# A change to a kernel

A Trainium2 kernel in Tile for eight cores. Each change is traced through the code before it is run; then its result is given, and at the end why.

## The inputs

From the reference program:

~~~python
D_MODEL = 1024
BATCH = 1
SEQ = 256
DEPTH = 1
CONV_DIM = 512
CONV_WIDTH = 31
CONV_GROUPS = 8
N_HEADS = 8
HEAD_DIM = 64
ATTN_DIM = N_HEADS * HEAD_DIM
Q_BLOCK = 128
N_EXPERTS = 64
TOP_K = 8
N_GROUPS = 8
TOPK_GROUPS = 4
EXPERT_DIM = 256
SHARED_DIM = 256
ROUTED_SCALE = 2.5
TOKEN_CHUNK_MAX = 1024
EPS = 1e-6
OFF_CONV = 0
OFF_Q = OFF_CONV + 2 * CONV_DIM
OFF_K = OFF_Q + ATTN_DIM
OFF_V = OFF_K + ATTN_DIM
OFF_F = OFF_V + ATTN_DIM
OFF_GC = OFF_F + N_HEADS
OFF_GA = OFF_GC + D_MODEL
IN_COLS = OFF_GA + D_MODEL
kernel_name = "hybrid_conformer_fox_moe_block"
_drawn_inputs = setup_float32
def setup_float32(seed: int = 0) -> dict:
    key = jax.random.key(0)
    ks = jax.random.split(key, 24)
    L, D = DEPTH, D_MODEL
    f32 = jnp.float32
    def nrm(k, shape, scale):
        return jax.random.normal(k, shape, f32) * scale
    return {
        "x": nrm(ks[0], (BATCH, SEQ, D), 1.0),
        "c": nrm(ks[1], (BATCH, D), 1.0),
        "w_ada": nrm(ks[2], (L, D, 6 * D), 0.1 * D ** -0.5),
        "b_ada": nrm(ks[3], (L, 6 * D), 0.02),
        "norm1_g": 1.0 + nrm(ks[4], (L, D), 0.02),
        "w_in": nrm(ks[5], (L, D, IN_COLS), D ** -0.5),
        "w_dw": nrm(ks[6], (L, CONV_WIDTH, CONV_DIM), CONV_WIDTH ** -0.5),
        "b_dw": nrm(ks[7], (L, CONV_DIM), 0.02),
        "conv_gn_g": 1.0 + nrm(ks[8], (L, CONV_DIM), 0.02),
        "conv_gn_b": nrm(ks[9], (L, CONV_DIM), 0.02),
        "w_conv_out": nrm(ks[10], (L, CONV_DIM, D), CONV_DIM ** -0.5),
        "q_norm_g": 1.0 + nrm(ks[11], (L, HEAD_DIM), 0.02),
        "k_norm_g": 1.0 + nrm(ks[12], (L, HEAD_DIM), 0.02),
        "b_forget": 2.0 + nrm(ks[13], (L, N_HEADS), 0.1),
        "w_attn_out": nrm(ks[14], (L, ATTN_DIM, D), ATTN_DIM ** -0.5),
        "w_out": nrm(ks[15], (L, D, D), D ** -0.5),
        "norm2_g": 1.0 + nrm(ks[16], (L, D), 0.02),
        "w_router": nrm(ks[17], (L, D, N_EXPERTS), D ** -0.5),
        "router_bias": nrm(ks[18], (L, N_EXPERTS), 0.01),
        "w_experts_gate_up": nrm(ks[19], (L, N_EXPERTS, D, 2 * EXPERT_DIM), D ** -0.5),
        "w_experts_down": nrm(ks[20], (L, N_EXPERTS, EXPERT_DIM, D), EXPERT_DIM ** -0.5),
        "w_shared_gate_up": nrm(ks[21], (L, D, 2 * SHARED_DIM), D ** -0.5),
        "w_shared_down": nrm(ks[22], (L, SHARED_DIM, D), SHARED_DIM ** -0.5),
    }
def setup_float32(seed=0):
    import zlib
    import numpy as np
    out = dict(_drawn_inputs(seed))
    spreads = {}
    factors = {'b_ada': 3.036,
     'norm1_g': 8.0,
     'w_dw': 2.863,
     'b_dw': 8.0,
     'conv_gn_g': 8.0,
     'conv_gn_b': 8.0,
     'q_norm_g': 8.0,
     'k_norm_g': 8.0,
     'b_forget': 8.0,
     'w_attn_out': 3.801,
     'norm2_g': 8.0,
     'router_bias': 6.606}
    for name, (base, spread) in spreads.items():
        noise = np.random.default_rng([zlib.crc32(name.encode()), seed]).standard_normal(out[name].shape)
        drawn = base * np.exp(spread * noise) if base else spread * noise
        out[name] = __import__('jax').numpy.asarray(drawn.astype(out[name].dtype))
    for name, factor in factors.items():
        out[name] = (out[name] * factor).astype(out[name].dtype)
    return out
def setup_inputs():
    return {k: jnp.asarray(v).astype(jnp.bfloat16) for k, v in setup_float32(0).items()}
~~~

## The kernel

This version passes the check below. Parts that the changes do not touch are left out, as marked.

~~~python
from concourse import bass, mybir
FP = mybir.dt.float32
BF = mybir.dt.bfloat16
AF = mybir.ActivationFunctionType
OP = mybir.AluOpType
AX = mybir.AxisListType
D = 1024
T = 256
KT = 8
OFF_Q, OFF_K, OFF_V, OFF_F, OFF_GC, OFF_GA = 1024, 1536, 2048, 2560, 2568, 3592
GROUPS = [list(range(8))]
EPS = 1e-6
def input_shard_spec():
    ax = ("core_a", "core_b", "hbm")
    return {
        "w_ada": (None, None, ax),
        "w_experts_gate_up": (None, ax, None, None),
        "w_experts_down": (None, ax, None, None),
    }
def kernel(tc, ins, outs):
    nc = tc.nc
    V, S, G, PE, SY = nc.vector, nc.scalar, nc.gpsimd, nc.tensor, nc.sync
# ... lines 23 to 25 left out
    with ExitStack() as st:
# ... lines 27 to 30 left out
        r3 = st.enter_context(tc.sbuf_pool(name="r3", bufs=1))
        xch = st.enter_context(tc.sbuf_pool(name="xch", bufs=1))
        S.preload_act_table_set("natural_log_exp_and_others")
        cvec = cst.tile([8, 128], BF, name="cvec")
        SY.dma_start(out=cvec[:], in_=ins["c"][0, :].rearrange("(r p) -> r p", p=128))
        xin = r1.tile([128, 2, D], BF, name="xin", offset=21536)
        vec = cst.tile([64, 128], BF, name="vec")
        for t in range(2):
            SY.dma_start(out=xin[:, t], in_=ins["x"][0, t * 128 : (t + 1) * 128, :])
        wada = r1.tile([128, KT, 768], BF, name="wada", offset=0)
# ... lines 41 to 46 left out
        dw = cst.tile([31, 2, 64], BF, name="dw")
        bdw = cst.tile([1, 64], BF, name="bdw")
        gnv = cst.tile([128, 2], BF, name="gnv")
        qkg = cst.tile([64, 2], BF, name="qkg")
        bfg = cst.tile([128, 1], BF, name="bfg")
        xown = cst.tile([32, D], BF, name="xown")
        win = r1.tile([128, KT, 193], BF, name="win", offset=12288)
        win2 = r1.tile([128, KT, 384], BF, name="win2", offset=15392)
# ... lines 55 to 60 left out
        def load_win(i):
            pos, off, n = sections[i]
            dst = win[:, :, pos : pos + n] if i < 4 else win2[:, :, pos - 193 : pos - 193 + n]
            SY.dma_start(out=dst, in_=winv[:, :, bass.ds(pid * n + off, n)])
        for i in range(4):
            load_win(i)
        modl = xch.tile([128, 6], FP, name="modl")
        moda = xch.tile([128, 8, 6], FP, name="moda")
        gc_s, ga_s = [xch.tile([128, 8, 32], FP, name=f"g{i}_s") for i in "ca"]
        gc_r, ga_r = [xch.tile([128, 8, 32], FP, name=f"g{i}_r") for i in "ca"]
        u_s = xch.tile([128, 8, 64], BF, name="u_s")
        u_r = xch.tile([128, 8, 64], BF, name="u_r")
        o_s = xch.tile([128, 8, 64], BF, name="o_s")
        o_r = xch.tile([128, 8, 64], BF, name="o_r")
        h_s = xch.tile([128, 256], BF, name="h_s")
        h_r = xch.tile([128, 8, 256], BF, name="h_r")
        cw_s = xch.tile([64, 32], BF, name="cw_s")
        cw_r = xch.tile([8, 8, 32], BF, name="cw_r")
        parts = ((0, 4), (4, 6), (6, 8))
        y_r = [xch.tile([128, 8, 32 * (b - a)], BF, name=f"y_r{i}") for i, (a, b) in enumerate(parts)]
        f_s = [xch.tile([32, 128 * (b - a)], BF, name=f"f_s{i}") for i, (a, b) in enumerate(parts)]
        f_all = xch.tile([128, 8, 256], BF, name="f_all")
# ... lines 83 to 89 left out
        )
        def send(i, dst, src, **kw):
            inc = cc.remote_dma_broadcast_einops(dst, src, remote_sem=cc.sems[i], **kw)
            cc.wait_inc(cc.sems[i], inc, acquire=[dst])
        def rsqrt(dst, src, scale, n, pool):
            p = src.shape[0]
            ln = pool.tile([p, n], FP, name="ln", bufs=2)
            S.activation(ln[:], src, AF.Ln, bias=eps[:p], scale=scale)
            S.activation(dst, ln[:], AF.Exp, scale=-0.5)
        w1 = st.enter_context(tc.sbuf_pool(name="w1", bufs=1))
        p1 = st.enter_context(tc.psum_pool(name="p1", bufs=1))
        def ps(shape, dt=FP):
            return p1.tile(shape, dt, name="ps", bufs=8)
        idf = cst.tile([128, 128], FP, name="idf")
        G.memset(idf[:], 0.0)
        G.affine_select(out=idf[:], in_=idf[:], compare_op=OP.not_equal, fill=1.0, base=0, pattern=[[-1, 128]], channel_multiplier=1)
        idb = cst.tile([128, 128], BF, name="idb")
        V.tensor_copy(idb[:], idf[:])
        onf = cst.tile([128, 128], FP, name="onf")
        G.memset(onf[:], 1.0)
        onb = cst.tile([2, 128], BF, name="onb")
        G.memset(onb[:], 1.0)
        eps = cst.tile([128, 1], FP, name="eps")
        G.memset(eps[:], EPS)
        ntri = cst.tile([128, 256], BF, name="ntri")
        G.memset(ntri[:], -1.0)
        G.affine_select(out=ntri[:], in_=ntri[:], compare_op=OP.is_ge, fill=0.0, base=0, pattern=[[1, 256]], channel_multiplier=-1)
        msk = cst.tile([128, 128], BF, name="msk")
        G.memset(msk[:], 0.0)
        G.affine_select(out=msk[:], in_=msk[:], compare_op=OP.is_ge, fill=-1e30, base=0, pattern=[[-1, 128]], channel_multiplier=1)
        us = cst.tile([128, 286], BF, name="us")
        G.memset(us[:, 0:30], 0.0)
        st.enter_context(tc.manual_schedule())
        zz = cst.tile([128, 512], BF, name="zz")
# ... lines 124 to 126 left out
        G.dma_start(out=xown[:], in_=ins["x"][0, bass.ds(pid * 32, 32), :])
        def warm(n):
            w_ = ps([128, 512])
            for _ in range(n):
                PE.matmul(w_[:], lhsT=zz[:, 0:128], rhs=zz[:], start=True, stop=True)
        def gate(ap):
            G.memset(ap, 0.0)
        cps = ps([128, 8], BF)
        PE.transpose(cps[:], cvec[:], idb[:8, :8])
        cT = w1.tile([128, 8], FP, name="cT")
        V.tensor_copy(cT[:], cps[:])
        ec = w1.tile([128, 8], FP, name="ec")
        S.activation(ec[:], cT[:], AF.Exp, scale=-1.0)
        V.tensor_scalar(out=ec[:], in0=ec[:], scalar1=1.0, scalar2=None, op0=OP.add)
        V.reciprocal(ec[:], ec[:])
        sc = w1.tile([128, 8], FP, name="sc")
        V.tensor_tensor(out=sc[:], in0=cT[:], in1=ec[:], op=OP.mult)
        schl = w1.tile([128, 8, 2], BF, name="schl")
        V.tensor_copy(schl[:, :, 0], sc[:])
        V.tensor_tensor(out=schl[:, :, 1], in0=sc[:], in1=schl[:, :, 0], op=OP.subtract)
        ssx = w1.tile([128, 2], FP, name="ssx")
        xnT = r2.tile([128, KT, T], FP, name="xnT", offset=0)
        sqx = r2.tile([128, 2, D], FP, name="sqx", offset=8192)
# ... lines 150 to 154 left out
        V.scalar_tensor_tensor(out=sqx[:, 1, :], in0=xin[:, 1, :], scalar=1.0, in1=xin[:, 1, :], op0=OP.mult, op1=OP.mult, accum_out=ssx[:, 1:2])
        rsx = w1.tile([128, 2], FP, name="rsx")
        rsqrt(rsx[:], ssx[:], 1.0 / D, 2, w1)
        rsxb = w1.tile([128, 2, 128], FP, name="eg")
        V.tensor_copy(rsxb[:], rsx[:].unsqueeze(2).to_broadcast([128, 2, 128]))
        mps = ps([128, 6, 2])
        def modulate(k0):
            for k in range(k0, k0 + 2):
                for i in range(6):
                    PE.matmul(mps[:, i, :], lhsT=wada[:, k, i * 128 : (i + 1) * 128], rhs=schl[:, k, :], start=(k == 0 and i == 0), stop=(k == KT - 1), skip_group_check=True)
# ... lines 165 to 172 left out
        rbs = w1.tile([128, T], FP, name="u32")
        S.copy(rbs[:], rbp[:])
        def normed(k2):
            V.tensor_tensor(out=xnT[:, 2 * k2 : 2 * k2 + 2, :], in0=xT[k2 // 2][:, 2 * (k2 % 2) : 2 * (k2 % 2) + 2, :], in1=rbs[:].unsqueeze(1).to_broadcast([128, 2, T]), op=OP.mult)
# ... lines 177 to 181 left out
        V.tensor_reduce(out=modl[:], in_=mps[:], axis=AX.X, op=OP.add)
# ... lines 183 to 193 left out
        wc = r3.tile([128, 4, D], BF, name="wc", offset=0)
# ... lines 195 to 198 left out
        wa = r3.tile([128, 4, D], BF, name="wa", offset=8192)
        SY.dma_start(out=wa[:], in_=ins["w_attn_out"][0].rearrange("(r p) n -> p r n", p=128))
        wo = r3.tile([128, KT, D], BF, name="wo", offset=16384)
        for i in range(2):
            SY.dma_start(out=wo[:, 4 * i : 4 * i + 4], in_=ins["w_out"][0].rearrange("(k p) n -> p k n", p=128)[:, 4 * i : 4 * i + 4])
        wr = cst.tile([128, KT, 64], BF, name="wr")
        SY.dma_start(out=wr[:], in_=ins["w_router"][0].rearrange("(k p) n -> p k n", p=128))
        rb = cst.tile([32, 64], BF, name="rb")
        SY.dma_start(out=rb[:], in_=ins["router_bias"][0:1, :].partition_broadcast(32))
        wsg = wts.tile([128, KT, 512], BF, name="wsg")
        wsgv = ins["w_shared_gate_up"][0].rearrange("(k p) n -> p k n", p=128)
        wsd = wts.tile([128, 2, D], BF, name="wsd")
        wg, wd = [None] * 8, [None] * 8
        late_g = {5: (r2, 0), 6: (r1, 0), 7: (r1, 8192)}
        late_d = {4: (r2, 12288), 5: (r2, 8192), 6: (r1, 16384), 7: (r1, 20480)}
        def load_half(e, i):
            SY.dma_start(out=wd[e][:, i], in_=ins["w_experts_down"][0, e, i * 128 : i * 128 + 128, :])
        def load_expert(e, which, gated=False, halves=False):
            late = (late_g, late_d)[which]
            shape = ([128, KT, 512], [128, 2, D])[which]
            nm = f"w{'gd'[which]}{e}"
            if e in late:
                a = late[e][0].tile(shape, BF, name=nm, offset=late[e][1])
            else:
                a = wts.tile(shape, BF, name=nm)
            if gated:
                gate(a[0:1, 0, 0:1])
            src = ins[("w_experts_gate_up", "w_experts_down")[which]][0, e]
            (wg, wd)[which][e] = a
            if not halves:
                SY.dma_start(out=a[:], in_=src.rearrange("(k p) n -> p k n", p=128))
# ... lines 230 to 232 left out
        vT = cst.tile([128, 64], FP, name="vT")
        V.tensor_copy(vT[:], vps[:])
        id2 = w1.tile([128, 64], FP, name="id2")
        V.tensor_tensor(out=id2[:], in0=idf[:, 0:64], in1=idf[:, 64:128], op=OP.add)
        dg = w1.tile([128, 32, 64], BF, name="dg")
        mod = cst.tile([128, 48], FP, name="mod")
        V.tensor_tensor(out=mod[:], in0=moda[:].rearrange("p r f -> p (r f)"), in1=vT[:, 0:48], op=OP.add)
        a1 = cst.tile([128, 8], FP, name="a1")
        V.scalar_tensor_tensor(out=a1[:], in0=mod[:, 8:16], scalar=1.0, in1=vT[:, 48:56], op0=OP.add, op1=OP.mult)
        shl = w1.tile([128, 8, 2], BF, name="shl")
        V.tensor_copy(shl[:, :, 0], mod[:, 0:8])
        V.tensor_tensor(out=shl[:, :, 1], in0=mod[:, 0:8], in1=shl[:, :, 0], op=OP.subtract)
        swp = ps([2, 193])
        hh = r2.tile([128, KT, T], BF, name="hh", offset=8192)
        hl = r2.tile([128, KT, T], BF, name="hl", offset=12288)
# ... lines 248 to 254 left out
        def projq(k):
            for t in range(2):
                for j, hx in enumerate((hh, hl)):
                    PE.matmul(q_[:, t, :], lhsT=hx[:, k, t * 128 : (t + 1) * 128], rhs=win[:, k, 0:193], start=(k == 0 and j == 0 and t == 0), stop=False, skip_group_check=True)
        def projT(p_, c0, ks):
            for k in ks:
                for j, hx in enumerate((hh, hl)):
                    PE.matmul(p_[:], lhsT=win2[:, k, c0 - 193 : c0 - 65], rhs=hx[:, k, :], start=(k == 0 and j == 0), stop=(k == KT - 1 and j == 1))
        ag, gc, ga = ps([128, T]), ps([128, T]), ps([128, T])
        bps0, bps = ps([128, 1, 2]), ps([128, 2, 2])
        def bias(i):
            for k in range(KT):
                PE.matmul(bps[:, i - 1, :] if i else bps0[:, 0, :], lhsT=win2[:, k, 128 * i : 128 * i + 128], rhs=shl[:, k, :], start=(k == 0), stop=(k == KT - 1))
# ... lines 268 to 277 left out
        wdw = w1.tile([128, 31], FP, name="wdw")
        V.tensor_copy(wdw[:], wtp[:])
        G.tensor_tensor(out=dg[:, 0:31], in0=id2[:].unsqueeze(1).to_broadcast([128, 31, 64]), in1=wdw[:].unsqueeze(2).to_broadcast([128, 31, 64]), op=OP.mult)
        sws = w1.tile([2, 2, 193], BF, name="sws")
        S.copy(sws[:, 0, :], swp[:])
        V.tensor_tensor(out=sws[:, 1, :], in0=swp[:], in1=sws[:, 0, :], op=OP.subtract)
# ... lines 284 to 287 left out
        xoT = cst.tile([128, KT, 32], FP, name="xoT")
        S.copy(xoT[:], xo_ps[:])
        projT(ag, 193, range(8))
        sqj = w1.tile([128, 2, 128], FP, name="sqj")
        S.activation(sqj[:], q_[:, :, 0:128], AF.Square)
        bia3 = w1.tile([128, 3], FP, name="bia3")
        V.tensor_reduce(out=bia3[:, 0:1], in_=bps0[:], axis=AX.X, op=OP.add)
        nbia = w1.tile([128, 1], FP, name="nbia")
        V.tensor_scalar(out=nbia[:], in0=bia3[:, 0:1], scalar1=-1.0, scalar2=None, op0=OP.mult)
        bf32 = w1.tile([128, 1], FP, name="bf32")
        V.tensor_copy(bf32[:], bfg[:])
        fl = w1.tile([128, 2], FP, name="fl")
        V.tensor_scalar(out=fl[:], in0=q_[:, :, 192], scalar1=bf32[:], scalar2=None, op0=OP.add)
        fa = w1.tile([128, 2], FP, name="fa")
        V.scalar_tensor_tensor(out=fa[:], in0=fl[:], scalar=-1.0, in1=fl[:], op0=OP.mult, op1=OP.min)
        ssq = w1.tile([128, 4], FP, name="ssq")
        V.tensor_reduce(out=ssq[:], in_=sqj[:].rearrange("p t (j d) -> p (t j) d", j=2), axis=AX.X, op=OP.add)
        fe = w1.tile([128, 2], FP, name="fe")
        S.activation(fe[:], fa[:], AF.Exp)
        S.activation(fe[:], fe[:], AF.Ln, bias=onf[:, 0:1])
        rsq = w1.tile([128, 4], FP, name="rsq")
        rsqrt(rsq[:], ssq[:], 1.0 / 64, 4, w1)
        lf = w1.tile([128, 2], FP, name="lf")
        V.scalar_tensor_tensor(out=lf[:], in0=fl[:], scalar=0.0, in1=fe[:], op0=OP.min, op1=OP.subtract)
        qkn = w1.tile([128, 2, 2, 64], FP, name="qkn")
        V.tensor_tensor(out=qkn[:], in0=q_[:, :, 0:128].rearrange("p t (j d) -> p t j d", j=2), in1=rsq[:].rearrange("p (t j) -> p t j", t=2).unsqueeze(3).to_broadcast([128, 2, 2, 64]), op=OP.mult)
        gqk = w1.tile([64, 2], FP, name="gqk")
        V.tensor_copy(gqk[:], qkg[:])
        gg = w1.tile([64, 1], FP, name="gg")
        V.scalar_tensor_tensor(out=gg[:], in0=gqk[:, 0:1], scalar=0.125, in1=gqk[:, 1:2], op0=OP.mult, op1=OP.mult)
        eg = w1.tile([64, T], FP, name="eg")
        S.activation(eg[:], ag[64:128, :], AF.Exp, bias=nbia[64:128, :], scale=-1.0)
        lfl = w1.tile([128, 2, 2], BF, name="lfl")
        V.tensor_copy(lfl[:, :, 0], lf[:])
        V.tensor_tensor(out=lfl[:, :, 1], in0=lf[:], in1=lfl[:, :, 0], op=OP.subtract)
        lfb = w1.tile([128, 2, 2, 128], BF, name="lfb")
# ... lines 324 to 330 left out
        qkh = w1.tile([64, 2, T], BF, name="qkh")
        qkl = w1.tile([64, 2, T], BF, name="qkl")
        V.tensor_scalar(out=eg[:], in0=eg[:], scalar1=1e18, scalar2=None, op0=OP.min)
# ... lines 334 to 337 left out
        V.scalar_tensor_tensor(out=qkl[:, 0, :], in0=qkT[:, 0, :], scalar=gg[:], in1=qkh[:, 0, :], op0=OP.mult, op1=OP.subtract)
        u32 = w1.tile([64, T], FP, name="u32")
        V.scalar_tensor_tensor(out=u32[:], in0=ag[0:64, :], scalar=bia3[0:64, 0:1], in1=eg[:], op0=OP.add, op1=OP.mult)
        V.tensor_tensor(out=qkl[:, 1, :], in0=qkT[:, 1, :], in1=qkh[:, 1, :], op=OP.subtract)
        S.copy(us[0:64, 30:], u32[:])
        V.tensor_tensor(out=us[64:128, 30:], in0=u32[:], in1=us[0:64, 30:], op=OP.subtract)
        vhl = w1.tile([128, 2, 2, 2, 64], BF, name="vhl")
        vb = q_[:, :, 128:192].unsqueeze(2).to_broadcast([128, 2, 2, 64])
        S.copy(vhl[:, :, 0], vb)
        prb = w1.tile([128, 2, T], FP, name="prb")
        mx = w1.tile([128, 2], FP, name="mx")
        sm = w1.tile([128, 2], FP, name="sm")
        ri = w1.tile([128, 2], FP, name="ri")
# ... lines 351 to 369 left out
        mv = w1.tile([128, 2, 2], FP, name="mv")
        rg = w1.tile([128, 2], FP, name="rg")
        cvs = [None, None]
        ey = w1.tile([128, 2, 128], FP, name="ey")
        y32 = w1.tile([128, 2, 128], FP, name="y32")
        def conv(t):
            cv = cvs[t] = ps([128, 64])
            PE.matmul(cv[:], lhsT=onb[0:1, :], rhs=bdw[:], start=True, stop=False)
            for k in range(31):
                PE.matmul(cv[:], lhsT=us[:, t * 128 + k : t * 128 + k + 128], rhs=dg[:, k, :], start=False, stop=(k == 30))
        def norm_stats(t):
            bs = w1.tile([128, 6], FP, name="bs", bufs=2)
            V.bn_stats(out=bs[:], in_=cvs[t][:])
            V.bn_aggr(out=mv[:, t, :], in_=bs[:])
            rsqrt(rg[:, t : t + 1], mv[:, t, 1:2], 1.0, 1, w1)
        def norm_apply(t):
            cn = w1.tile([128, 2, 64], FP, name="cn", bufs=2)
            V.tensor_scalar(out=cn[:], in0=cvs[t][:].unsqueeze(1).to_broadcast([128, 2, 64]), scalar1=mv[:, t, 0:1], scalar2=rg[:, t : t + 1], op0=OP.subtract, op1=OP.mult)
            return cn
        yT = ps([128, 2, 128])
        def turn(t, cn):
            PE.transpose(yT[:, t, :], cn[:].rearrange("p a b -> p (a b)"), idf[:])
        A2A = dict(rearrange="R p S f -> S p R f")
        conv(0)
        gnf = w1.tile([128, 4], FP, name="gnf")
        V.tensor_copy(gnf[:, 0:2], gnv[:])
        V.tensor_scalar(out=gnf[:, 2:4], in0=gnv[:], scalar1=-1.0, scalar2=None, op0=OP.mult)
        V.tensor_tensor(out=vhl[:, :, 1], in0=vb, in1=vhl[:, :, 0], op=OP.subtract)
        conv(1)
        norm_stats(0)
        def normalize(t):
            n = 128 * (t + 1)
            V.reciprocal(ri[:, t : t + 1], sm[:, t : t + 1])
            V.tensor_scalar(out=prb[:, t, :n], in0=prb[:, t, :n], scalar1=ri[:, t : t + 1], scalar2=None, op0=OP.mult)
        def silu_e(t):
            S.activation(ey[:, t], yT[:, t], AF.Exp, bias=gnf[:, 3:4], scale=gnf[:, 2:3])
        def silu_v(t):
            V.tensor_scalar(out=ey[:, t], in0=ey[:, t], scalar1=1e18, scalar2=None, op0=OP.min)
            V.tensor_scalar(out=y32[:, t], in0=yT[:, t], scalar1=gnf[:, 0:1], scalar2=gnf[:, 1:2], op0=OP.mult, op1=OP.add)
        def silu_s(t):
            S.activation(ey[:, t], ey[:, t], AF.Ln, bias=onf[:, 0:1])
            S.activation(ey[:, t], ey[:, t], AF.Exp, scale=-1.0)
        def u_hi(t):
            V.tensor_tensor(out=y32[:, t], in0=y32[:, t], in1=ey[:, t], op=OP.mult)
            S.copy(u_s[:, 4 * t : 4 * t + 4, 0:32], y32[:, t].rearrange("p (s f) -> p s f", s=4))
        def u_lo(t, eng):
            eng.tensor_tensor(out=u_s[:, 4 * t : 4 * t + 4, 32:64], in0=y32[:, t].rearrange("p (s f) -> p s f", s=4), in1=u_s[:, 4 * t : 4 * t + 4, 0:32], op=OP.subtract)
# ... lines 417 to 428 left out
        pth = w1.tile([128, 3, 128], BF, name="pth")
        ptl = w1.tile([128, 3, 128], BF, name="ptl")
        S.copy(pth[:], ptp[:])
        V.tensor_tensor(out=ptl[:], in0=ptp[:], in1=pth[:], op=OP.subtract)
        projT(gc, 321, range(5, 8))
        bias(2)
        V.tensor_reduce(out=bia3[:, 1:3], in_=bps[:], axis=AX.X, op=OP.add)
        V.tensor_scalar(out=gc_s[:], in0=gc[:].rearrange("p (s f) -> p s f", s=8), scalar1=bia3[:, 1:2], scalar2=-40.0, op0=OP.add, op1=OP.max)
# ... lines 437 to 440 left out
        V.tensor_scalar(out=ey[:, 1], in0=ey[:, 1], scalar1=1e18, scalar2=None, op0=OP.min)
# ... lines 442 to 451 left out
        V.tensor_scalar(out=y32[:, 1], in0=yT[:, 1], scalar1=gnf[:, 0:1], scalar2=gnf[:, 1:2], op0=OP.mult, op1=OP.add)
        V.tensor_tensor(out=o_s[:, :, 32:64], in0=ov, in1=o_s[:, :, 0:32], op=OP.subtract)
# ... lines 454 to 466 left out
        def pairs(src, nm):
            c_ = w1.tile([128, 4, 64], BF, name=nm)
            v_ = src[:].rearrange("p (i j) f -> p i j f", j=2)
            V.tensor_copy(c_[0:64], v_[0:64, :, 0, :])
            V.tensor_copy(c_[64:128], v_[64:128, :, 1, :])
            return c_
        def sigm(src, nm):
            s_ = w1.tile([128, 8, 32], FP, name=nm)
            S.activation(s_[:], src[:], AF.Exp, scale=-1.0)
            S.activation(s_[:], s_[:], AF.Ln, bias=onf[:, 0:1])
            S.activation(s_[:], s_[:], AF.Exp, scale=-1.0)
            return s_
        def yproj(w_, src):
            p_ = [ps([128, 4, 64]) for _ in range(2)]
            for nt in range(8):
                for r in range(4):
                    PE.matmul(p_[nt // 4][:, nt % 4, :], lhsT=w_[:, r, nt * 128 : (nt + 1) * 128], rhs=src[:, r, :], start=(r == 0), stop=(r == 3))
            return p_
        def half(t, h):
            return t[:, 4 * h : 4 * h + 4]
        def fold(dst, p_, h):
            V.tensor_reduce(out=half(dst, h), in_=p_[h][:].rearrange("p k (j t) -> p k t j", j=2), axis=AX.X, op=OP.add)
        def tt(dst, x_, y_, op, h, eng=None):
            (eng or V).tensor_tensor(out=half(dst, h), in0=half(x_, h), in1=half(y_, h), op=op)
        def bk(ap):
            return ap.unsqueeze(2).to_broadcast([128, KT, 32])
        warm(3)
        oc = pairs(o_r, "oc_")
        V.tensor_scalar(out=ga_s[:], in0=ga[:].rearrange("p (s f) -> p s f", s=8), scalar1=bia3[:, 2:3], scalar2=-40.0, op0=OP.add, op1=OP.max)
# ... lines 496 to 498 left out
        uc = pairs(u_r, "uc_")
        pc = yproj(wc, uc)
        sga = sigm(ga_r, "u32")
        ya = w1.tile([128, KT, 32], FP, name="sqj")
        yc = w1.tile([128, KT, 32], FP, name="qkn")
        mg = w1.tile([128, KT, 64], BF, name="qkh")
# ... lines 505 to 510 left out
        def mg_hi(h):
            S.copy(half(mg, h)[:, :, 0:32], half(yc, h))
        def mg_lo(h):
            V.tensor_tensor(out=half(mg, h)[:, :, 32:64], in0=half(yc, h), in1=half(mg, h)[:, :, 0:32], op=OP.subtract)
# ... lines 515 to 522 left out
        a2 = cst.tile([128, 8], FP, name="a2")
        V.scalar_tensor_tensor(out=a2[:], in0=mod[:, 32:40], scalar=1.0, in1=vT[:, 56:64], op0=OP.add, op1=OP.mult)
# ... lines 525 to 530 left out
        x1 = w1.tile([128, KT, 32], FP, name="qkl")
        x1k = cst.tile([128, KT, 32], FP, name="x1k")
        sq = w1.tile([128, KT, 32], FP, name="lfb")
        h2 = w1.tile([128, KT, 32], FP, name="vhl")
# ... lines 535 to 537 left out
        sqr = w1.tile([128, 2, 32], FP, name="sqr")
# ... lines 539 to 548 left out
        rs2 = w1.tile([128, 32], FP, name="rs2")
        rsqrt(rs2[:], rp[:], 1.0 / D, 32, w1)
        h2h = h_s[:].rearrange("p (k t) -> p k t", k=KT)
        h2l = w1.tile([128, KT, 32], BF, name="h2l")
        rs2b, sh2b = rs2[:].unsqueeze(1).to_broadcast([128, KT, 32]), bk(mod[:, 24:32])
        def split(dst, x_, y_, op):
            for eng, ks in ((V, slice(0, 5)), (G, slice(5, KT))):
                eng.tensor_tensor(out=dst[:, ks], in0=x_[:, ks], in1=y_[:, ks], op=op)
# ... lines 557 to 566 left out
        for i, x_ in enumerate((h2h, h2l)):
            for k in range(KT):
                PE.matmul(lp[:], lhsT=x_[:, k, :], rhs=wr[:, k, :], start=(i == 0 and k == 0), stop=(i == 1 and k == KT - 1))
        sp = ps([128, 4, 32])
        for f in range(4):
            for k in range(KT):
                PE.matmul(sp[:, f, :], lhsT=wsg[:, k, f * 128 : (f + 1) * 128], rhs=h2h[:, k, :], start=(k == 0), stop=(k == KT - 1))
        y_s = [r3.tile([128, 8, 32 * (b - a)], BF, name=f"y_s{i}", offset=512 * a) for i, (a, b) in enumerate(parts)]
        cwb = r3.tile([128, 8, T], BF, name="cwb", offset=12288)
        acts = [r3.tile([128, 2, T], BF, name=f"ac{e}", offset=4096 + 1024 * e) for e in range(8)]
        sgs = [r3.tile([128, 2, T], BF, name=f"sg{e}", offset=16384 + 1024 * e) for e in range(2)]
        ucs = [r3.tile([128, 2, T], BF, name=f"uc{e}", offset=18432 + 1024 * e) for e in range(2)]
        acc = [None] * 8
        hsel = [r3.tile([128, KT, T], BF, name=f"hs{i}", offset=20480 + 4096 * i) for i in range(2)]
        rkb = r3.tile([128, 6, T], BF, name="rkb", offset=28672)
        iot = r3.tile([128, T], BF, name="iot", offset=31744)
        G.iota(iot[:], [[1, T]], base=1, channel_multiplier=0, allow_small_or_imprecise_dtypes=True)
        pcol = w1.tile([128, 2], FP, name="pcol")
        G.iota(pcol[:], [[128, 2]], base=1, channel_multiplier=1, allow_small_or_imprecise_dtypes=True)
        def gate_up_half(e, p_, j):
            for f in range(2):
                dst = p_[:, f, :].rearrange("p (r t) -> p r t", r=8)
                for k in range(KT):
                    PE.matmul(dst, lhsT=wg[e][:, k, j * 256 + f * 128 : j * 256 + f * 128 + 128], rhs=h_r[:, :, k * 32 : (k + 1) * 32], start=(k == 0), stop=(k == KT - 1))
        def act(e, up):
            uc = ucs[e % 2]
            V.tensor_tensor(out=uc[:], in0=up[:], in1=cwb[:, e, :].unsqueeze(1).to_broadcast([128, 2, T]), op=OP.mult)
            V.tensor_tensor(out=acts[e][:], in0=uc[:], in1=sgs[e % 2][:], op=OP.mult)
        def down(e, part):
            for nt in range(*parts[part]):
                if acc[nt] is None:
                    if nt < 6:
                        b_ = ps([128, 2, T])
                        acc[nt], acc[nt + 1] = b_[:, 0, :], b_[:, 1, :]
                    else:
                        b_ = ps([128, T])
                        acc[nt] = b_[:]
                for k in range(2):
                    PE.matmul(acc[nt], lhsT=wd[e][:, k, nt * 128 : (nt + 1) * 128], rhs=acts[e][:, k, :], start=(e == 0 and k == 0 and (nt >= 6 or nt % 2 == 0)), stop=(e == 7 and k == 1), skip_group_check=True)
        def evac(part):
            a, b = parts[part]
            yv = y_s[part][:].rearrange("p s (n t) -> p s n t", n=b - a)
            for nt in range(a, b):
                src, g2 = acc[nt].rearrange("p (s t) -> p s t", s=8), mod[:, 40 + nt : 41 + nt]
                if nt in (0, 1, 6):
                    V.tensor_scalar(out=yv[:, :, nt - a, :], in0=src, scalar1=g2, scalar2=None, op0=OP.mult)
                else:
                    S.mul(yv[:, :, nt - a, :], src, g2)
            send(6 + part, y_r[part][:], y_s[part][:], rearrange="R p S f -> S p R f")
        def finish1(part):
            a, b = parts[part]
            fp = ps([128, 32 * (b - a)])
            PE.matmul(fp[:], lhsT=idf[:], rhs=xs[:, a:b, :].rearrange("p k t -> p (k t)"), start=True, stop=False)
            if part == 2:
                warm(2)
            for r in range(8):
                PE.matmul(fp[:], lhsT=idb[:], rhs=y_r[part][:, r, :], start=False, stop=(r == 7))
            return fp
        def finish2(part, fp):
            a, b = parts[part]
            n = b - a
            fb = w1.tile([128, 4, 32], BF, name="fb", bufs=2)
            V.tensor_copy(fb[:, :n], fp[:].rearrange("p (k t) -> p k t", k=n))
            ft = ps([32, 512], BF)
            for k in range(n):
                PE.transpose(ft[:, k * 128 : (k + 1) * 128], fb[:, k, :], idb[:])
            V.tensor_copy(f_s[part][:], ft[:, : n * 128])
            send(9 + part, f_r[part], f_s[part][:], repeat="R p (q f) -> S (q p) R f", sizes={"q": n // 2})
            for q in range(n // 2):
                c0 = a * 128 + q * 256
                SY.dma_start(out=out[0][:, c0 : c0 + 256].rearrange("(r p) f -> p r f", r=8), in_=f_r[part][q * 32 : (q + 1) * 32])
        gp0, up0 = ps([128, 2, T]), ps([128, 2, T])
        gate_up_half(0, gp0, 0)
        gate_up_half(0, up0, 1)
        scr = w1.tile([32, 64], FP, name="scr")
        S.activation(scr[:], lp[:], AF.Exp, scale=-1.0)
        S.copy(hsel[0][:].rearrange("p k (r t) -> p k r t", r=8), h_r[:].rearrange("p r (k t) -> p k r t", k=KT))
        V.tensor_scalar(out=scr[:], in0=scr[:], scalar1=1.0, scalar2=None, op0=OP.add)
        V.reciprocal(scr[:], scr[:])
        bia = w1.tile([32, 64], FP, name="bia")
        V.tensor_tensor(out=bia[:], in0=scr[:], in1=rb[:], op=OP.add)
        g8 = w1.tile([32, 8, 8], FP, name="g8")
        for g in range(8):
            V.max(out=g8[:, g, :], in_=bia[:, g * 8 : (g + 1) * 8])
        gs = w1.tile([32, 8], FP, name="gs")
        V.tensor_tensor(out=gs[:], in0=g8[:, :, 0], in1=g8[:, :, 1], op=OP.add)
        gt8 = w1.tile([32, 8], FP, name="gt8")
        V.max(out=gt8[:], in_=gs[:])
        V.memset(gt8[:, 4:8], 3e38)
        gr = w1.tile([32, 8], FP, name="gr")
        V.match_replace(out=gr[:], in_to_replace=gt8[:], in_values=gs[:], imm_value=-3e30)
        pen = w1.tile([32, 8], FP, name="pen")
        V.tensor_tensor(out=pen[:], in0=gr[:], in1=gs[:], op=OP.is_equal)
        b3 = bia[:].rearrange("p (g e) -> p g e", g=8)
        V.scalar_tensor_tensor(out=b3, in0=pen[:].unsqueeze(2).to_broadcast([32, 8, 8]), scalar=-1e30, in1=b3, op0=OP.mult, op1=OP.add)
        t8 = w1.tile([32, 8], FP, name="t8")
        V.max(out=t8[:], in_=bia[:])
        rep = w1.tile([32, 64], FP, name="rep")
        V.match_replace(out=rep[:], in_to_replace=t8[:], in_values=bia[:], imm_value=-3e30)
        sel = w1.tile([32, 64], FP, name="sel")
        V.tensor_tensor(out=sel[:], in0=rep[:], in1=bia[:], op=OP.not_equal)
        wsum = w1.tile([32, 1], FP, name="wsum")
        cw = w1.tile([32, 64], FP, name="cw")
        V.scalar_tensor_tensor(out=cw[:], in0=sel[:], scalar=1.0, in1=scr[:], op0=OP.mult, op1=OP.mult, accum_out=wsum[:])
        V.reciprocal(wsum[:], wsum[:])
        V.tensor_scalar(out=cw[:], in0=cw[:], scalar1=wsum[:], scalar2=2.5, op0=OP.mult, op1=OP.mult)
        sa = w1.tile([128, 2, 32], FP, name="sa")
        S.activation(sa[:], sp[:, 0:2, :], AF.Silu)
        sb = w1.tile([128, 2, 32], BF, name="sb")
        V.tensor_tensor(out=sb[:], in0=sa[:], in1=sp[:, 2:4, :], op=OP.mult)
        S.activation(sgs[0][:], gp0[:], AF.Silu)
        cwp = ps([64, 32])
        PE.transpose(cwp[:], cw[:], idf[:32, :32])
        w1_hn = w1.tile([128, 2, D], BF, name="dg")
        hn_ps = [ps([128, KT, 128], BF) for _ in range(2)]
        for t in range(2):
            for k in range(KT):
                PE.transpose(hn_ps[t][:, k, :], hsel[0][:, k, t * 128 : (t + 1) * 128], idb[:])
        V.tensor_copy(cw_s[:], cwp[:])
        for t in range(2):
            S.copy(w1_hn[:, t, :], hn_ps[t][:].rearrange("p k n -> p (k n)"))
        inc5 = cc.remote_dma_broadcast_einops(cw_r[:], cw_s[:], remote_sem=cc.sems[5], rearrange="R (S e) t -> S e R t")
        load_expert(2, 0, gated=True)
        for e, which in ((3, 0), (4, 0), (5, 0), (6, 0), (4, 1), (5, 1), (7, 0), (6, 1), (7, 1)):
            load_expert(e, which)
        cc.wait_inc(cc.sems[5], inc5, acquire=[cw_r[:]])
        sdp = ps([128, KT, 32])
        for nt in range(8):
            for k in range(2):
                PE.matmul(sdp[:, nt, :], lhsT=wsd[:, k, nt * 128 : (nt + 1) * 128], rhs=sb[:, k, :], start=(k == 0), stop=(k == 1))
        cwr = cw_r[:].rearrange("p r t -> p (r t)")
        mk = w1.tile([8, T], BF, name="sqj")
        V.tensor_scalar(out=mk[:], in0=cwr, scalar1=0.0, scalar2=None, op0=OP.is_gt)
        rk = w1.tile([8, T], FP, name="lfb")
        V.tensor_tensor_scan(out=rk[:], data0=onf[0:8, 0:1].to_broadcast([8, T]), data1=mk[:], initial=0.0, op0=OP.mult, op1=OP.add)
        rkm = w1.tile([8, T], BF, name="qkn")
        V.tensor_tensor(out=rkm[:], in0=rk[:], in1=mk[:], op=OP.mult)
        sels = [w1.tile([128, 2, T], BF, name=nm) for nm in ("eg", "u32")]
        selTs = [w1.tile([128, 2, T], BF, name=nm) for nm in ("ey", "y32")]
        ans = [w1.tile([128, 2, T], BF, name=nm) for nm in ("qkh", "qkl")]
        for an in ans:
            G.memset(an[:, 1, :], 0.0)
        def make_sel(e):
            for t in range(2):
                V.tensor_scalar(out=sels[e % 2][:, t, :], in0=iot[:], scalar1=rm[:, t, e : e + 1], scalar2=None, op0=OP.is_equal)
        def make_selT(e):
            for c in range(2):
                V.tensor_scalar(out=selTs[e % 2][:, c, :], in0=rkb[:, e - 2, :], scalar1=pcol[:, c : c + 1], scalar2=None, op0=OP.is_equal)
        def bcast(dst, src, e):
            cp = ps([128, 2, T])
            for j in range(2):
                PE.matmul(cp[:, j, :], lhsT=idb[0:8, e + j : e + j + 1].to_broadcast([8, 128]), rhs=src, start=True, stop=True)
            S.copy(dst, cp[:])
        gp1, up1 = ps([128, 2, T]), ps([128, 2, T])
        gate_up_half(1, gp1, 0)
        bcast(cwb[:, 0:2, :], cwr, 0)
        npz = ps([1, 8])
        PE.matmul(npz[:], lhsT=rk[:, T - 1 : T], rhs=idf[0:8, 0:8], start=True, stop=True)
        rmp = ps([128, 2, 8], BF)
        for t in range(2):
            PE.transpose(rmp[:, t, :], rkm[:, t * 128 : (t + 1) * 128], idb[0:8, 0:8])
        ni = w1.tile([1, 2, 8], mybir.dt.int32, name="ni")
        V.tensor_scalar(out=ni[:, 0, :], in0=npz[:], scalar1=1.0, scalar2=None, op0=OP.max)
        nx = w1.tile([1, 8], FP, name="nx")
        V.tensor_scalar(out=nx[:], in0=npz[:], scalar1=128.0, scalar2=127.0, op0=OP.is_gt, op1=OP.mult)
        V.tensor_scalar(out=ni[:, 1, :], in0=nx[:], scalar1=1.0, scalar2=None, op0=OP.add)
        rm = w1.tile([128, 2, 8], FP, name="rm")
        V.tensor_copy(rm[:], rmp[:])
        make_sel(2)
        why = "clamped to 1 from below, and no expert has more than all 256 tokens"
        shp, shm = {}, {}
        def lengths(engs, pat):
            kinds = {PE: mybir.EngineType.PE, S: mybir.EngineType.Activation, V: mybir.EngineType.DVE}
            for row, regs, p in ((0, shp, pat), (1, shm, lambda m: pat(m, 128))):
                if row and V in engs:
                    engs = [g for g in engs if g is not V]
                if not engs:
                    continue
                _, vals = nc.values_load_multi_w_load_instructions(
                    ni[0:1, row, 2:8], engines={kinds[g] for g in engs}, min_val=1, max_val=256, skip_runtime_bounds_check_because=why
                )
                for g in engs:
                    regs[g] = [g.shape_register(6 * row + i) for i in range(6)]
                    for i in range(0, 6, 3):
                        g.move_shape(regs[g][i : i + 3], [p(v) for v in vals[i : i + 3]])
        def dyn(g, ap, e, regs=None):
            return ap.shape_from_register((regs or shp)[g][e - 2])
        bcast(rkb[:, 0:2, :], rkm[:], 2)
        bcast(cwb[:, 2:4, :], cwr, 2)
        for e in (4, 6):
            bcast(rkb[:, e - 2 : e, :], rkm[:], e)
            bcast(cwb[:, e : e + 2, :], cwr, e)
        gate_up_half(1, up1, 1)
        S.activation(sgs[1][:], gp1[:], AF.Silu)
        act(0, up0)
        xs = cst.tile([128, KT, 32], FP, name="xs")
        V.tensor_tensor(out=xs[:], in0=sdp[:], in1=bk(mod[:, 40:48]), op=OP.mult)
        V.tensor_tensor(out=xs[:], in0=xs[:], in1=x1k[:], op=OP.add)
        lengths([PE], lambda n, w=256: [(1, n)])
        lengths([S, V], lambda n, w=256: [(1, n), (w if w == 256 else 128, 2)])
        hnat = w1_hn
        def gather(e, engs=(S, V)):
            for b in range(4):
                g_ = ps([128, 2, T])
                for kk in range(2):
                    k = 2 * b + kk
                    for t in range(2):
                        PE.matmul(dyn(PE, g_[:, kk, :], e), lhsT=hnat[:, t, k * 128 : (k + 1) * 128], rhs=dyn(PE, sels[e % 2][:, t, :], e), start=(t == 0), stop=(t == 1))
                g = engs[b % 2]
                hv, gv = dyn(g, hsel[e % 2][:, 2 * b : 2 * b + 2, :], e), dyn(g, g_[:], e)
                if g is S:
                    S.activation(hv, gv, AF.Copy)
                else:
                    V.tensor_copy(hv, gv)
        def gate_up_s(e):
            gp, up = ps([128, 2, T]), ps([128, 2, T])
            for f in range(4):
                for k in range(KT):
                    PE.matmul(dyn(PE, (gp, up)[f // 2][:, f % 2, :], e), lhsT=wg[e][:, k, f * 128 : (f + 1) * 128], rhs=dyn(PE, hsel[e % 2][:, k, :], e), start=(k == 0), stop=(k == KT - 1))
            S.activation(dyn(S, sgs[e % 2][:], e), dyn(S, gp[:], e), AF.Silu)
            V.tensor_copy(dyn(V, ucs[e % 2][:], e), dyn(V, up[:], e))
            V.tensor_tensor(out=ucs[e % 2][:], in0=ucs[e % 2][:], in1=sgs[e % 2][:], op=OP.mult)
        def turn_s(e):
            tp = ps([128, 2, T], BF)
            an = ans[e % 2]
            for f in range(2):
                PE.transpose(tp[:, 0, f * 128 : (f + 1) * 128], ucs[e % 2][:, f, 0:128], idb[:])
            for f in range(2):
                PE.matmul(dyn(PE, tp[:, 1, f * 128 : (f + 1) * 128], e, shm), lhsT=ucs[e % 2][:, f, 128:256], rhs=dyn(PE, idb[:], e, shm), is_transpose=True, start=True, stop=True)
            S.copy(an[:, 0, :], tp[:, 0, :])
            S.activation(dyn(S, an[:, 1, :].rearrange("p (f n) -> p f n", f=2), e, shm), dyn(S, tp[:, 1, :].rearrange("p (f n) -> p f n", f=2), e, shm), AF.Copy)
        def expand(e):
            xp_ = ps([128, 2, T])
            an, sT = ans[e % 2], selTs[e % 2]
            for f in range(2):
                PE.matmul(xp_[:, f, :], lhsT=an[:, 0, f * 128 : (f + 1) * 128], rhs=sT[:, 0, :], start=True, stop=False, skip_group_check=True)
                for h in range(2):
                    hs_ = slice(h * 128, h * 128 + 128)
                    PE.matmul(dyn(PE, xp_[:, f, hs_], e, shm), lhsT=an[:, 1, f * 128 : (f + 1) * 128], rhs=dyn(PE, sT[:, 1, hs_], e, shm), start=False, stop=True, skip_group_check=True)
            V.tensor_tensor(out=acts[e][:], in0=xp_[:], in1=cwb[:, e, :].unsqueeze(1).to_broadcast([128, 2, T]), op=OP.mult)
        make_sel(3)
        gather(2, (S, S))
        act(1, up1)
        down(0, 0)
        gate_up_s(2)
        gather(3)
        make_selT(2)
        down(1, 0)
        turn_s(2)
        make_selT(3)
        make_sel(4)
        for e in range(3, 7):
            gate_up_s(e)
            expand(e - 1)
            gather(e + 1)
            make_selT(e + 1)
            if e < 6:
                make_sel(e + 2)
            if e > 3:
                down(e - 2, 0)
            else:
                down(0, 1)
                down(1, 1)
                warm(1)
            turn_s(e)
        down(5, 0)
        expand(6)
        gate_up_s(7)
        down(6, 0)
        turn_s(7)
        down(2, 1)
        down(3, 1)
        expand(7)
        down(4, 1)
        down(5, 1)
        down(7, 0)
        evac(0)
        down(6, 1)
        down(7, 1)
        evac(1)
        for e in range(8):
            down(e, 2)
        evac(2)
        finish2(0, finish1(0))
# ... lines 851 to 853 left out
~~~

## The check

Each version is built for the chip and then run in the instruction-level simulator with its race detector on. The run must end, and the outputs must be finite and agree with the reference within bounds. A version can fail by a data race, a semaphore race, a deadlock, NaN or inf, wrong values, a read of memory that it has not written, or a refusal by the build. The simulator fills memory that was never written with NaN and refuses most reads of bytes that still belong to an earlier tile. Tile gives a tile its slot at its first write; tiles of one tag take their slots in the order in which the code first writes them, while other ready work may be reordered; a deadlock over slots is found when the kernel is built.

## Change 1, to the kernel above

~~~diff
--- before.py
+++ after.py
@@ -578,8 +578,8 @@
         ucs = [r3.tile([128, 2, T], BF, name=f"uc{e}", offset=18432 + 1024 * e) for e in range(2)]
         acc = [None] * 8
         hsel = [r3.tile([128, KT, T], BF, name=f"hs{i}", offset=20480 + 4096 * i) for i in range(2)]
-        rkb = r3.tile([128, 6, T], BF, name="rkb", offset=28672)
-        iot = r3.tile([128, T], BF, name="iot", offset=31744)
+        rkb = r3.tile([128, 7, T], BF, name="rkb", offset=28672)
+        iot = r3.tile([128, T], BF, name="iot", offset=32256)
         G.iota(iot[:], [[1, T]], base=1, channel_multiplier=0, allow_small_or_imprecise_dtypes=True)
         pcol = w1.tile([128, 2], FP, name="pcol")
         G.iota(pcol[:], [[128, 2]], base=1, channel_multiplier=1, allow_small_or_imprecise_dtypes=True)
@@ -588,11 +588,8 @@
                 dst = p_[:, f, :].rearrange("p (r t) -> p r t", r=8)
                 for k in range(KT):
                     PE.matmul(dst, lhsT=wg[e][:, k, j * 256 + f * 128 : j * 256 + f * 128 + 128], rhs=h_r[:, :, k * 32 : (k + 1) * 32], start=(k == 0), stop=(k == KT - 1))
-        def act(e, up):
-            uc = ucs[e % 2]
-            V.tensor_tensor(out=uc[:], in0=up[:], in1=cwb[:, e, :].unsqueeze(1).to_broadcast([128, 2, T]), op=OP.mult)
-            V.tensor_tensor(out=acts[e][:], in0=uc[:], in1=sgs[e % 2][:], op=OP.mult)
         def down(e, part):
+            first = acc[parts[part][0]] is None
             for nt in range(*parts[part]):
                 if acc[nt] is None:
                     if nt < 6:
@@ -602,7 +599,7 @@
                         b_ = ps([128, T])
                         acc[nt] = b_[:]
                 for k in range(2):
-                    PE.matmul(acc[nt], lhsT=wd[e][:, k, nt * 128 : (nt + 1) * 128], rhs=acts[e][:, k, :], start=(e == 0 and k == 0 and (nt >= 6 or nt % 2 == 0)), stop=(e == 7 and k == 1), skip_group_check=True)
+                    PE.matmul(acc[nt], lhsT=wd[e][:, k, nt * 128 : (nt + 1) * 128], rhs=acts[e][:, k, :], start=(first and k == 0 and (nt >= 6 or nt % 2 == 0)), stop=(e == 7 and k == 1), skip_group_check=True)
         def evac(part):
             a, b = parts[part]
             yv = y_s[part][:].rearrange("p s (n t) -> p s n t", n=b - a)
@@ -635,6 +632,8 @@
             for q in range(n // 2):
                 c0 = a * 128 + q * 256
                 SY.dma_start(out=out[0][:, c0 : c0 + 256].rearrange("(r p) f -> p r f", r=8), in_=f_r[part][q * 32 : (q + 1) * 32])
+        for a in (ucs[1], sgs[1]):
+            G.memset(a[:], 0.0)
         gp0, up0 = ps([128, 2, T]), ps([128, 2, T])
         gate_up_half(0, gp0, 0)
         gate_up_half(0, up0, 1)
@@ -683,17 +682,12 @@
             for k in range(KT):
                 PE.transpose(hn_ps[t][:, k, :], hsel[0][:, k, t * 128 : (t + 1) * 128], idb[:])
         V.tensor_copy(cw_s[:], cwp[:])
-        for t in range(2):
-            S.copy(w1_hn[:, t, :], hn_ps[t][:].rearrange("p k n -> p (k n)"))
+        V.tensor_tensor(out=ucs[0][:], in0=up0[:], in1=sgs[0][:], op=OP.mult)
         inc5 = cc.remote_dma_broadcast_einops(cw_r[:], cw_s[:], remote_sem=cc.sems[5], rearrange="R (S e) t -> S e R t")
         load_expert(2, 0, gated=True)
-        for e, which in ((3, 0), (4, 0), (5, 0), (6, 0), (4, 1), (5, 1), (7, 0), (6, 1), (7, 1)):
+        for e, which in ((3, 0), (4, 0), (5, 0), (6, 0), (4, 1), (7, 0), (5, 1), (6, 1), (7, 1)):
             load_expert(e, which)
         cc.wait_inc(cc.sems[5], inc5, acquire=[cw_r[:]])
-        sdp = ps([128, KT, 32])
-        for nt in range(8):
-            for k in range(2):
-                PE.matmul(sdp[:, nt, :], lhsT=wsd[:, k, nt * 128 : (nt + 1) * 128], rhs=sb[:, k, :], start=(k == 0), stop=(k == 1))
         cwr = cw_r[:].rearrange("p r t -> p (r t)")
         mk = w1.tile([8, T], BF, name="sqj")
         V.tensor_scalar(out=mk[:], in0=cwr, scalar1=0.0, scalar2=None, op0=OP.is_gt)
@@ -711,28 +705,37 @@
                 V.tensor_scalar(out=sels[e % 2][:, t, :], in0=iot[:], scalar1=rm[:, t, e : e + 1], scalar2=None, op0=OP.is_equal)
         def make_selT(e):
             for c in range(2):
-                V.tensor_scalar(out=selTs[e % 2][:, c, :], in0=rkb[:, e - 2, :], scalar1=pcol[:, c : c + 1], scalar2=None, op0=OP.is_equal)
+                V.tensor_scalar(out=selTs[e % 2][:, c, :], in0=rkb[:, e - 1, :], scalar1=pcol[:, c : c + 1], scalar2=None, op0=OP.is_equal)
         def bcast(dst, src, e):
-            cp = ps([128, 2, T])
-            for j in range(2):
+            n = dst.shape[1]
+            cp = ps([128, n, T])
+            for j in range(n):
                 PE.matmul(cp[:, j, :], lhsT=idb[0:8, e + j : e + j + 1].to_broadcast([8, 128]), rhs=src, start=True, stop=True)
             S.copy(dst, cp[:])
-        gp1, up1 = ps([128, 2, T]), ps([128, 2, T])
-        gate_up_half(1, gp1, 0)
+        def hn_copy(t):
+            S.copy(w1_hn[:, t, :], hn_ps[t][:].rearrange("p k n -> p (k n)"))
+        sdp = ps([128, KT, 32])
+        for nt in range(8):
+            for k in range(2):
+                PE.matmul(sdp[:, nt, :], lhsT=wsd[:, k, nt * 128 : (nt + 1) * 128], rhs=sb[:, k, :], start=(k == 0), stop=(k == 1))
+        hn_copy(0)
         bcast(cwb[:, 0:2, :], cwr, 0)
+        hn_copy(1)
+        bcast(cwb[:, 2:4, :], cwr, 2)
         npz = ps([1, 8])
         PE.matmul(npz[:], lhsT=rk[:, T - 1 : T], rhs=idf[0:8, 0:8], start=True, stop=True)
         rmp = ps([128, 2, 8], BF)
         for t in range(2):
             PE.transpose(rmp[:, t, :], rkm[:, t * 128 : (t + 1) * 128], idb[0:8, 0:8])
+        V.tensor_tensor(out=acts[0][:], in0=ucs[0][:], in1=cwb[:, 0, :].unsqueeze(1).to_broadcast([128, 2, T]), op=OP.mult)
+        rm = w1.tile([128, 2, 8], FP, name="rm")
         ni = w1.tile([1, 2, 8], mybir.dt.int32, name="ni")
         V.tensor_scalar(out=ni[:, 0, :], in0=npz[:], scalar1=1.0, scalar2=None, op0=OP.max)
         nx = w1.tile([1, 8], FP, name="nx")
         V.tensor_scalar(out=nx[:], in0=npz[:], scalar1=128.0, scalar2=127.0, op0=OP.is_gt, op1=OP.mult)
         V.tensor_scalar(out=ni[:, 1, :], in0=nx[:], scalar1=1.0, scalar2=None, op0=OP.add)
-        rm = w1.tile([128, 2, 8], FP, name="rm")
         V.tensor_copy(rm[:], rmp[:])
-        make_sel(2)
+        make_sel(1)
         why = "clamped to 1 from below, and no expert has more than all 256 tokens"
         shp, shm = {}, {}
         def lengths(engs, pat):
@@ -743,22 +746,17 @@
                 if not engs:
                     continue
                 _, vals = nc.values_load_multi_w_load_instructions(
-                    ni[0:1, row, 2:8], engines={kinds[g] for g in engs}, min_val=1, max_val=256, skip_runtime_bounds_check_because=why
+                    ni[0:1, row, 1:8], engines={kinds[g] for g in engs}, min_val=1, max_val=256, skip_runtime_bounds_check_because=why
                 )
                 for g in engs:
-                    regs[g] = [g.shape_register(6 * row + i) for i in range(6)]
-                    for i in range(0, 6, 3):
+                    regs[g] = [g.shape_register(7 * row + i) for i in range(7)]
+                    for i in range(0, 7, 3):
                         g.move_shape(regs[g][i : i + 3], [p(v) for v in vals[i : i + 3]])
         def dyn(g, ap, e, regs=None):
-            return ap.shape_from_register((regs or shp)[g][e - 2])
-        bcast(rkb[:, 0:2, :], rkm[:], 2)
-        bcast(cwb[:, 2:4, :], cwr, 2)
-        for e in (4, 6):
-            bcast(rkb[:, e - 2 : e, :], rkm[:], e)
-            bcast(cwb[:, e : e + 2, :], cwr, e)
-        gate_up_half(1, up1, 1)
-        S.activation(sgs[1][:], gp1[:], AF.Silu)
-        act(0, up0)
+            return ap.shape_from_register((regs or shp)[g][e - 1])
+        bcast(rkb[:, 0:2, :], rkm[:], 1)
+        bcast(rkb[:, 2:4, :], rkm[:], 3)
+        down(0, 0)
         xs = cst.tile([128, KT, 32], FP, name="xs")
         V.tensor_tensor(out=xs[:], in0=sdp[:], in1=bk(mod[:, 40:48]), op=OP.mult)
         V.tensor_tensor(out=xs[:], in0=xs[:], in1=x1k[:], op=OP.add)
@@ -804,39 +802,40 @@
                     hs_ = slice(h * 128, h * 128 + 128)
                     PE.matmul(dyn(PE, xp_[:, f, hs_], e, shm), lhsT=an[:, 1, f * 128 : (f + 1) * 128], rhs=dyn(PE, sT[:, 1, hs_], e, shm), start=False, stop=True, skip_group_check=True)
             V.tensor_tensor(out=acts[e][:], in0=xp_[:], in1=cwb[:, e, :].unsqueeze(1).to_broadcast([128, 2, T]), op=OP.mult)
+        make_sel(2)
+        gather(1, (S, S))
+        bcast(cwb[:, 4:6, :], cwr, 4)
+        bcast(rkb[:, 4:6, :], rkm[:], 5)
+        gate_up_s(1)
+        gather(2)
+        make_selT(1)
+        bcast(cwb[:, 6:8, :], cwr, 6)
+        turn_s(1)
+        make_selT(2)
         make_sel(3)
-        gather(2, (S, S))
-        act(1, up1)
-        down(0, 0)
-        gate_up_s(2)
-        gather(3)
-        make_selT(2)
-        down(1, 0)
-        turn_s(2)
-        make_selT(3)
-        make_sel(4)
-        for e in range(3, 7):
+        bcast(rkb[:, 6:7, :], rkm[:], 7)
+        for e in range(2, 7):
             gate_up_s(e)
             expand(e - 1)
             gather(e + 1)
             make_selT(e + 1)
             if e < 6:
                 make_sel(e + 2)
-            if e > 3:
+            if e > 2:
                 down(e - 2, 0)
             else:
                 down(0, 1)
-                down(1, 1)
-                warm(1)
             turn_s(e)
+        expand(6)
+        for e in range(1, 4):
+            down(e, 1)
+        gate_up_s(7)
+        for e in range(1, 4):
+            down(e, 2)
+        turn_s(7)
         down(5, 0)
-        expand(6)
-        gate_up_s(7)
+        expand(7)
         down(6, 0)
-        turn_s(7)
-        down(2, 1)
-        down(3, 1)
-        expand(7)
         down(4, 1)
         down(5, 1)
         down(7, 0)
@@ -844,7 +843,7 @@
         down(6, 1)
         down(7, 1)
         evac(1)
-        for e in range(8):
+        for e in (0, 4, 5, 6, 7):
             down(e, 2)
         evac(2)
         finish2(0, finish1(0))
~~~

### Trace

1. The hunks in order.
- `rkb` grows to `[128, 7, T]`; `iot` moves to offset 32256.
- `act` is removed; `down` takes `start` from `first` instead of `e == 0`.
- G memsets of `ucs[1]` and `sgs[1]` are added.
- `ucs[0]` becomes `up0 * sgs[0]`; the `w1_hn` copies and the `sdp` matmuls move later; the load of `(7, 0)` precedes `(5, 1)`.
- `make_selT` indexes `rkb` by `e - 1`; `bcast` takes its width from `dst`; `gp1` and `up1` go; `acts[0]` is formed from `ucs[0]` and `cwb`.
- `lengths` covers seven experts with registers `7 * row + i`; `dyn` indexes by `e - 1`.
- Expert 1 joins the gathered pipeline; the `down` calls are reordered, with part 2 opened early.

2. Space in r3. `rkb` is 7 × 256 × 2 = 3584 bytes, so it spans 28672 to 32256. `iot` is 512 bytes, 32256 to 32768. `wo` at 16384 holds 8 × 1024 × 2 = 16384 bytes, so it already ends at 32768. `hsel[1]` ends at 20480 + 8192 = 28672. Nothing overlaps or grows the region.

3. Are all columns of `ucs[1]` and `sgs[1]` written before the full-width product? `gate_up_s(1)` writes only n columns of each, then runs `V.tensor_tensor(out=ucs[e % 2][:], in0=ucs[e % 2][:], in1=sgs[e % 2][:]...)` over all 256. The removed `act(1, up1)` and the Silu of `gp1` used to fill both buffers. `for a in (ucs[1], sgs[1]): G.memset(a[:], 0.0)` now fills them; both lie in SBUF, so GpSimd may write them. `sgs[0]` is filled by the Silu of `gp0`, and `ucs[0]` by the new product, which has one PSUM input and one SBUF input, legal on VectorE. `hsel[1]` is first written by `gather(1)` at n columns and read by `gate_up_s(1)` at the same n.

4. Could stale columns become inf and give NaN against a zero of `selTs`? Columns of `ucs[0]` beyond n now hold `up0 * sgs[0]` and are multiplied again by `sgs[0]` in passes 2, 4 and 6. With gate values of a few tens at most, that gives about 1e8, finite in bf16. The matching rows of `selTs` are zero because no rank exceeds n. The second half of `ans` is zeroed by `G.memset(an[:, 1, :], 0.0)`.

5. Expert indices. `bcast(rkb[:, 0:2, :], rkm[:], 1)` fills rows for experts 1 and 2; start 3 fills rows 2 and 3, start 5 rows 4 and 5, and `rkb[:, 6:7, :]` with start 7 fills row 6 from `idb[0:8, 7:8]` at width 1. `make_selT(e)` reads row e − 1, which matches. Row 6 is written before the loop, whereas `make_selT(7)` runs at e = 6. `cwb` rows 4 to 7 are filled before `expand(4)` at e = 5.

6. Register count: `ni[0:1, row, 1:8]` gives seven values, and `regs[6:7]` in the last trip of `range(0, 7, 3)` holds one register with one value. `dyn` uses e − 1, which is 0 for expert 1 and 6 for expert 7. Numbers run from 0 to 13, against 0 to 11 before. The Trainium skill does not say how many shape registers there are, so this remains an open risk that no printed line turns into a refusal.

7. Double buffers. `make_sel(1)` writes `sels[1]` and `make_sel(2)` writes `sels[0]`; `make_sel(3)` overwrites `sels[1]` after `gather(1)`. At e = 2, `gather(3)` precedes `make_sel(4)`; at e = 5, `gather(6)` precedes `make_sel(7)`. For `selTs`, `expand(1)` at e = 2 precedes `make_selT(3)`, and `expand(5)` at e = 6 precedes `make_selT(7)`. `ans[1]` is written by `turn_s(1)` and read by `expand(1)` before `turn_s(3)`. `ucs[0]` is read for `acts[0]` before `gate_up_s(2)`.

8. Delayed copies: does `gather(1)` find `w1_hn` written? `hn_copy(0)` and `hn_copy(1)` both stand before it. `hsel[0]`, the source of the transposes, is overwritten only at `gather(2)`. `acts[0]` reads `cwb[:, 0, :]` after `bcast(cwb[:, 0:2, :], cwr, 0)`, and `rm` is copied from `rmp` before `make_sel(1)`.

9. Each `down` counted.
- Part 0: 0 before the loop, 1 to 4 at e = 3 to 6, then 5, 6, 7.
- Part 1: 0 at e = 2, then 1 to 3, 4, 5, 6, 7.
- Part 2: 1, 2, 3, then 0, 4, 5, 6, 7.

Each expert appears once per part, and 7 comes last, where `stop` is set. Each `acts[e]` of experts 1 to 7 has its `expand` earlier: `down(1, 0)` at e = 3 follows `expand(1)` at e = 2, and `down(6, 0)` follows `expand(7)`.

10. Would part 2, opened by expert 1, accumulate onto stale PSUM? The old `e == 0` test would have failed here. `first = acc[parts[part][0]] is None` is evaluated before the allocation: at `down(1, 2)` `acc[6]` is None, so both nt 6 and nt 7 get `start`, each in its own bank; at `down(0, 2)` it is False. In part 0, nt 0 starts the bank and finishes k = 0 and 1 before nt 1 writes with clear bits. The Trainium skill states that a start clears the bits of the whole 2 KiB bank in the written quadrants, and that a later non-start write then overwrites. The order fits that.

11. PSUM slots, eight of tag `ps`. Around the router: `lp`, `sp`, `gp0`, `up0`, `cwp` and two `hn_ps` make seven, as before. Later `sdp`, two `hn_ps` and the `bcast` tiles live together, and readers printed earlier free the first group. In the loop three banks belong to accumulators and five rotate. After `down(1, 2)` five are held and three remain; `turn_s(7)` and `expand(7)` need one each, and their readers follow directly. `evac(0)` then frees two before `finish1`. No tile needs a slot whose release stands later in the code.

12. Load order: `wg7` occupies r1 8192 to 16384, over the end of `wada`, `win` and the start of `win2`, whose readers finished before or in the projections; `wd5` still loads before `down(5, 0)`. The initial loads of `wg[1]` and the early `wd` are not printed, but `gate_up_half(1)` already used all of `wg[1]`.

13. Weighing. No fault was found on the printed lines. The riskiest new access is the full-width read of `ucs[1]` and `sgs[1]`, closed by the two memsets; next is the reordered part 2, closed by `first`. The remaining doubt is a build limit on fourteen shape registers. The version is expected to pass.

Verdict before the run: it passes the check (chance of passing: 82 in 100).

### Result

The version passed the check.

## Why change 1 passed

A near version read memory that it had not written, or went out of bounds:

~~~text
concourse.bass_interp.WorkerFailure: Worker process crashed during simulation: 1 (exit code 1), 2 (exit code 1), 3 (exit code 1), 4 (exit code 1), 5 (exit code 1), 6 (exit code 1), 7 (exit code 1), 8 (exit code 1)
Worker 1 raised RuntimeError: Attempt to read data for sbuf tensor uc1_1052 (id: 152) accessed memory that's potentially conflicting with
- wo_339 (line 201, id: 61)
(The other workers' errors are in this exception's `raised`, and on stderr.)
~~~

From that version to this one:

~~~diff
--- before.py
+++ after.py
@@ -633,4 +633,6 @@
                 c0 = a * 128 + q * 256
                 SY.dma_start(out=out[0][:, c0 : c0 + 256].rearrange("(r p) f -> p r f", r=8), in_=f_r[part][q * 32 : (q + 1) * 32])
+        for a in (ucs[1], sgs[1]):
+            G.memset(a[:], 0.0)
         gp0, up0 = ps([128, 2, T]), ps([128, 2, T])
         gate_up_half(0, gp0, 0)
~~~

The easiest place to break was the first full-width use of `ucs[1]`. With expert 1 moved into the gathered pipeline, `gate_up_s(1)` writes only n columns through `V.tensor_copy(dyn(V, ucs[e % 2][:], e), ...)` and the Silu into `sgs[1]`. It then multiplies all 256 columns: `out=ucs[e % 2][:], in0=ucs[e % 2][:], in1=sgs[e % 2][:]`. Formerly the Silu of `gp1` and `act(1, up1)` filled both buffers whole; both are removed.

`for a in (ucs[1], sgs[1]): G.memset(a[:], 0.0)` replaces them. The near version lacks exactly these lines. Its message names a read of `uc1` whose bytes may still belong to `wo`: `ucs[1]` starts at 18432 + 1024 = 19456 in r3, inside `wo`, which spans 16384 to 32768. The message names no instruction, but the full-width product is the first line in the code that reads `ucs[1]`, and the later reads take what it wrote. The rule comes from the check: most reads of bytes that still belong to an earlier tile are refused.

The even pair needs no memset: `sgs[0]` comes whole from `gp0`, and `ucs[0]` from `up0[:]` times `sgs[0][:]`. `first` likewise moves part 2's start to expert 1, which now opens its banks; the PSUM skill page says a start clears the written bits of the bank.

On a chip. No chip run of this version is shown, and a pass in the simulator leaves that open.

The trace in hindsight. The forecast was right. Step 3 decided it: it asked who fills the columns beyond n and named the memset, the only lines in which the near version differs.

The count in step 11 holds: nt 0 to 3 take two banks for part 0, nt 4 and 5 share one for part 1, and nt 6 and 7 take two for part 2, so after `down(1, 2)` five are held and three remain.

Step 12 rested on unprinted loads, and step 11's router count on partly unprinted tiles. The pass settles the doubt in step 6: fourteen shape registers were accepted.

To carry over. When a buffer's first user changes from a whole write to one sized by a register, find every later full-width read and the line that fills the remaining columns, above all where the offset reuses an earlier tile's bytes.
